# A change to a kernel

A Trainium2 kernel in raw Bass. Each change is traced through the code before it is run; then its result is given, and at the end why.

## The inputs

From the reference program:

~~~python
D_MODEL = 1024
BATCH = 1
SEQ = 512
DEPTH = 1
MEM_LEN = 256
RMS_EPS = 1e-6
SB_HEADS = 16
SB_HEAD_DIM = 64
SB_WIDTH = SB_HEADS * SB_HEAD_DIM
SB_BLOCK = 128
CONV_WIDTH = D_MODEL
CONV_K = 3
IN_COLS = 3 * SB_WIDTH + 3 * CONV_WIDTH + 2 * D_MODEL
IN_SPLITS = (SB_WIDTH, 2 * SB_WIDTH, 3 * SB_WIDTH,
             3 * SB_WIDTH + CONV_WIDTH, 3 * SB_WIDTH + 2 * CONV_WIDTH, 3 * SB_WIDTH + 3 * CONV_WIDTH,
             3 * SB_WIDTH + 3 * CONV_WIDTH + D_MODEL)
XATTN_HEADS = 4
XATTN_HEAD_DIM = D_MODEL // XATTN_HEADS
PEER_HEADS = 8
PEER_N_KEYS = 128
PEER_N_EXPERTS = PEER_N_KEYS * PEER_N_KEYS
PEER_KEY_DIM = 256
PEER_HALF = PEER_KEY_DIM // 2
PEER_TOPK = 16
PEER_TOKEN_CHUNK = 128
kernel_name = "hybrid_sb_shortconv_xmem_peer"
_drawn_inputs = setup_inputs
def setup_inputs(seed: int = 0) -> dict:
    key = jax.random.key(seed)
    ks = jax.random.split(key, 24)
    def w(k, shape, fan_in):
        return jax.random.normal(k, shape, jnp.float32) * (fan_in ** -0.5)
    def gain(k, shape):
        return 1.0 + 0.02 * jax.random.normal(k, shape, jnp.float32)
    L = DEPTH
    return {
        "x": jax.random.normal(ks[0], (BATCH, SEQ, D_MODEL), jnp.float32),
        "mem": jax.random.normal(ks[1], (BATCH, MEM_LEN, D_MODEL), jnp.float32),
        "norm_mix": gain(ks[2], (L, D_MODEL)),
        "w_in": w(ks[3], (L, D_MODEL, IN_COLS), D_MODEL),
        "conv_w": w(ks[4], (L, CONV_K, CONV_WIDTH), CONV_K),
        "w_branch_attn": w(ks[5], (L, SB_WIDTH, D_MODEL), SB_WIDTH),
        "w_branch_conv": w(ks[6], (L, CONV_WIDTH, D_MODEL), CONV_WIDTH),
        "w_out": w(ks[7], (L, D_MODEL, D_MODEL), D_MODEL),
        "norm_xattn": gain(ks[8], (L, D_MODEL)),
        "norm_mem": gain(ks[9], (L, D_MODEL)),
        "xattn_wq": w(ks[10], (L, D_MODEL, XATTN_HEADS * XATTN_HEAD_DIM), D_MODEL),
        "xattn_wk": w(ks[11], (L, D_MODEL, XATTN_HEADS * XATTN_HEAD_DIM), D_MODEL),
        "xattn_wv": w(ks[12], (L, D_MODEL, XATTN_HEADS * XATTN_HEAD_DIM), D_MODEL),
        "xattn_wo": w(ks[13], (L, XATTN_HEADS * XATTN_HEAD_DIM, D_MODEL), XATTN_HEADS * XATTN_HEAD_DIM),
        "norm_ffn": gain(ks[14], (L, D_MODEL)),
        "peer_w_query": w(ks[15], (L, D_MODEL, PEER_HEADS * PEER_KEY_DIM), D_MODEL),
        "peer_sub_keys": w(ks[16], (L, PEER_HEADS, 2, PEER_N_KEYS, PEER_HALF), PEER_HALF),
        "peer_u": w(ks[17], (L, PEER_N_EXPERTS, D_MODEL), D_MODEL),
        "peer_v": w(ks[18], (L, PEER_N_EXPERTS, D_MODEL), PEER_HEADS),
        "norm_final": gain(ks[19], (D_MODEL,)),
    }
def setup_inputs(seed=0):
    import zlib
    import numpy as np
    out = dict(_drawn_inputs(seed))
    spreads = {}
    factors = {'norm_xattn': 8.0, 'norm_mem': 6.338, 'norm_final': 8.047, 'norm_ffn': 8.0}
    for name, (base, spread) in spreads.items():
        noise = np.random.default_rng([zlib.crc32(name.encode()), seed]).standard_normal(out[name].shape)
        drawn = base * np.exp(spread * noise) if base else spread * noise
        out[name] = __import__('jax').numpy.asarray(drawn.astype(out[name].dtype))
    for name, factor in factors.items():
        out[name] = (out[name] * factor).astype(out[name].dtype)
    return out
~~~

## The kernel

This version passes the check below. Parts that the changes do not touch are left out, as marked.

~~~python
from contextlib import ExitStack
import concourse.bass as bass
from concourse import mybir
F32 = mybir.dt.float32
U32 = mybir.dt.uint32
F32R = mybir.dt.float32r
ALU = mybir.AluOpType
ACT = mybir.ActivationFunctionType
AX = mybir.AxisListType
P = 128
BANK = 512
EPS = 1e-6
GELU_C = 2.0 * 0.7978845608028654
GELU_FLOOR = -50.0
LOWEST = -3.0e38
KB = 1024
def build_trunk(nc, x, mem, norm_mix, w_in, conv_w, w_branch_attn, w_branch_conv, w_out,
                norm_xattn, norm_mem, xattn_wq, xattn_wk, xattn_wv, xattn_wo,
                norm_ffn, peer_w_query, peer_sub_keys, peer_u, peer_v, norm_final, out):
    D = x.shape[2]
    SEQ = x.shape[1]
    M = mem.shape[1]
    KT = D // P
    TT = SEQ // P
    SBH, DH = 16, 64
    XH, XD = 4, D // 4
    PH, NK, TOPK = peer_sub_keys.shape[1], peer_sub_keys.shape[3], 16
    CONVK = conv_w.shape[1]
    NROW = 3 * KT + CONVK * KT
    NQ = 2 * PH
    HT = 2
    HN = HT * P
    assert SBH * DH == D and (KT, TT, M // P, NK, TOPK, PH) == (8, 4, 2, 128, 16, 8)
    XSCALE = float(XD) ** -0.5
    def attention_units(h):
        units = []
        for p in range(SBH // 2):
# ... lines 38 to 45 left out
            if p:
                units += [("cj", h, 3 * p), ("cj", h, 3 * p + 1), ("c", h, a)]
            else:
                units += [("v", h, 1), ("c", h, a), ("cj", h, 0), ("cj", h, 1)]
            units += [("hi", h, b), ("lo", h, b), ("cjb", h, 3 * p + 1), ("cj", h, 3 * p + 2), ("wexp", h, a),
                      ("c", h, b), ("taken", h, 3 * p), ("taken", h, 3 * p + 1), ("wexp", h, b), ("cjb", h, 3 * p + 2)]
        return units + [("y", h, SBH // 2 - 1), ("yout", h, SBH // 2 - 1), ("taken", h, 3 * SBH // 2 - 1)]
    def front_units(h):
        units = [("param", h, 0)] if h == 0 else []
        if h == 0:
            units += [("n1a", h, i) for i in range(HT)]
        units += [("n1", h, i) for i in range(HT)]
        units += [("q", h, p) for p in range(4)] + [("k", h, p) for p in range(4)]
        units += [("v", h, 0)]
# ... lines 60 to 62 left out
        for p in range(4):
            units += [(kind, h, 2 * p + b) for kind in ("gc", "ga", "wc", "wa") for b in range(2)]
        memory = [("xk", h, p) for p in range(4)] if h == 0 else []
        values = [("xv", h, c) for c in range(2)] if h == 0 else []
        units += [("wo", h, 0), ("wo", h, 1), ("n2a", h, 0), ("wob", h, 1)] + memory[:1]
        units += [("n2", h, 0), ("n2a", h, 1)] + memory[1:2] + [("xq", h, 0), ("n2", h, 1)] + memory[2:]
        units += [("xqb", h, 0), ("xq", h, 1), ("s", h, 0), ("xq", h, 2), ("xq", h, 3)] + values[:1]
        units += [("s", h, 1)] + values[1:]
        for half in range(2):
            units += [("p", h, half)] + [("o", h, 4 * half + m) for m in range(4)]
        units += [("xo", h, 0), ("xo", h, 1), ("n3a", h, 0), ("xob", h, 1), ("n3", h, 0), ("n3a", h, 1)]
        units += [("pq", h, 0), ("n3", h, 1), ("pqb", h, 0)]
        units += [("pq", h, j) for j in range(1, PH - 2)]
        if h == 0:
            units += [("n1a", 1, i) for i in range(HT)]
        units += [("pq", h, j) for j in range(PH - 2, PH + 1)]
        return units
    FRONT = [front_units(h) for h in range(2)]
    def jobs_of(kind, n):
        if kind == "pq":
            return (2 * (n < PH) + 1) * (n > 0)
        if (kind, n) == ("xq", 0):
            return 0
        return {"param": 1, "n1": 2, "q": 2, "k": 2, "v": 2, "keys": 1, "memn": 2, "cj": 1, "gc": 1, "ga": 1, "wc": 1,
                "wa": 1, "wo": 2, "xk": 2, "n2": 2, "xq": 2, "xv": 2, "p": 2, "o": 1, "xo": 2,
                "n3": 2}.get(kind, 0)
    FIRST = {unit: n for n, unit in enumerate(u for u in FRONT[0] + FRONT[1] if u[0] in ("xq", "pq") and u[2] == 0)}
    NJB, JB0 = 3, 5
    JOB = {}
    count = 0
    for unit in FRONT[0] + FRONT[1]:
        JOB[unit] = count
        count += jobs_of(unit[0], unit[2])
    NJOBS = count
    RS = 6
    COLQ, COLK, COLV, COLX, COLB, COLC, COLGA, COLGC = (KT * n for n in range(8))
    w_in2 = w_in[0]
    PAIRED = {"q": (w_in2, COLQ), "k": (w_in2, COLK), "xk": (xattn_wk[0], 0), "xq": (xattn_wq[0], 0),
              "pq": (peer_w_query[0], 0)}
    SINGLE = {"gc": (w_in2, COLGC), "ga": (w_in2, COLGA), "wc": (w_branch_conv[0], 0), "wa": (w_branch_attn[0], 0)}
    BY_TOKENS = {"v": (w_in2, COLV), "wo": (w_out[0], 0), "xv": (xattn_wv[0], 0), "xo": (xattn_wo[0], 0)}
    LOADS = []
    CHUNK = {}
    def feature_loads(w2, col, closes):
        for a in range(2):
            LOADS.append((w2.rearrange("(k p) n -> p k n", p=P)[:, 4 * a:4 * a + 4, P * col:P * col + 2 * P], closes))
    def token_loads(w2, col, closes):
        for a in range(4):
            LOADS.append((w2.rearrange("(k p) n -> p k n", p=P)[:, 2 * a:2 * a + 2, P * col:P * col + BANK], closes))
    for unit in FRONT[0] + FRONT[1]:
        kind, h, n = unit
        CHUNK[unit] = len(LOADS)
        if kind in PAIRED and not (kind == "pq" and n == PH):
            feature_loads(PAIRED[kind][0], PAIRED[kind][1] + 2 * n,
                          ("first", 2 * FIRST[unit] + 2) if unit in FIRST else JOB[unit] + 1)
        elif kind in SINGLE:
            if n % 2 == 0:
                feature_loads(SINGLE[kind][0], SINGLE[kind][1] + n, JOB[(kind, h, n + 1)])
            else:
                CHUNK[unit] = CHUNK[(kind, h, n - 1)]
        elif kind == "cj":
            if n % 2 == 0:
                feature_loads(w_in2, (COLX, COLC, COLB)[n % 6 // 2] + 2 * (n // 6), JOB[(kind, h, n + 1)])
            else:
                CHUNK[unit] = CHUNK[(kind, h, n - 1)]
        elif kind in BY_TOKENS:
            token_loads(BY_TOKENS[kind][0], BY_TOKENS[kind][1] + 4 * n, JOB[unit] + 1)
    STEPS = TT * PH * TOPK
    HSTEPS = STEPS // 2
    GROUPS = TT * PH
    HG = GROUPS // 2
    URING, VRING, DRING, GRING, IRING = 8, 8, 8, 4, 8
    CHUNKS, BLOCKS = 64, 128
    def spread(first, last, count):
        return [HSTEPS + first + n * (last - first) // count for n in range(count)]
    T_SLOT = HSTEPS + 8
    CH_SLOT = spread(12, 46, 32) + spread(151, 177, 32)
    BLK_SLOT = spread(48, 149, 64) + spread(179, 260, 64)
    V_SLOT = (spread(24, 46, 22) + spread(48, 150, 14) + spread(151, 177, 84) + spread(179, 256, 110)
              + spread(256, 280, 26))
    V_AHEAD, DIAG_AHEAD, DIAG_BEHIND = 4, 2, 4
    END = V_SLOT[-1] + DIAG_BEHIND + 1
    ADD_SLOT = HSTEPS + 150
    LAST_ADD, LAST_NORMS = STEPS + 9, STEPS + 18
    FIN_SLOT = {2: HSTEPS + 225}
    V_OF, DIAG_OF, PAIR_OF = {}, {}, {}
    for m, slot in enumerate(V_SLOT):
        V_OF.setdefault(slot + V_AHEAD, []).append(m)
        DIAG_OF.setdefault(slot + (DIAG_BEHIND if slot >= STEPS - 16 else -DIAG_AHEAD), []).append(m)
        if m % 2:
            PAIR_OF.setdefault(slot, []).append(m - 1)
    V_LATE = next(m for m in range(HSTEPS) if V_SLOT[m] >= CH_SLOT[32])
    V_LAST = next(m for m in range(HSTEPS) if V_SLOT[m] + V_AHEAD >= STEPS + 6)
    V_PLACE = []
    ring = [("v", n, None) for n in range(6)]
    uses = {}
    for m in range(HSTEPS):
        if m == V_LATE:
            ring = [("v", n, None) for n in (6, 7)] + ring
        if m == V_LAST:
            ring = [("u", n, None) for n in range(URING)] + ring
        kind, n, before = ring.pop(0)
        uses[(kind, n)] = uses.get((kind, n), STEPS // URING if kind == "u" else 0) + 1
        V_PLACE.append((kind, n, uses[(kind, n)], before))
        ring.append((kind, n, m))
    def group(g):
        return (g // 2, g % 2, 0) if g < HG else ((g - HG) % PH, (g - HG) // PH, 1)
    COST = {"n1": 1, "q": 7, "k": 7, "v": 7, "z": 1, "c": 1.5, "y": 1, "cj": 2.2, "gc": 3.5, "ga": 3.5, "wc": 3.5,
            "wa": 3.5, "wo": 7, "wob": 3.5, "n2": 1, "xq": 7, "xqb": 3.5, "s": 1, "p": 1, "o": 1, "xo": 7, "xob": 3.5,
            "n3": 1, "pq": 7.5, "pqb": 3.5}
    def cost(unit):
        by_tile = unit[0] in ("wo", "xo") and unit[2] == 1 or unit[0] in ("xq", "pq") and unit[2] == 0
        return 3.5 if by_tile else COST.get(unit[0], 0)
    S_FIRST, S_LAST = 20, 253
    total = sum(cost(unit) for unit in FRONT[1])
    SLOT = {}
    seen = 0
    for unit in FRONT[1]:
        SLOT[unit] = S_FIRST + int((S_LAST - S_FIRST) * seen / total)
        seen += cost(unit)
    with ExitStack() as ctx:
        base = nc.sbuf_base
        base += -base % 32
        def at(name, shape, kb, dt=F32):
            return nc.alloc_sbuf_tensor_at(name, shape, dt, offset=base + int(kb * KB))
        def sem(name):
            return ctx.enter_context(nc.semaphore(name))
        hbuf = at("hbuf", [P, TT, D], 0)
        u_rows = at("u_rows", [P, URING, D], 16)
        mem_tok = at("mem_tok", [P, 2, D], 16)
        memT = at("memT", [P, KT, M], 24)
        keys_raw = at("keys_raw", [P, NQ, P], 32)
        mem_nb = at("mem_nb", [P, 2, D], 40)
        sc1 = at("sc1", [P, PH, HT, 2, NK], 48)
        rows = at("rows", [NROW, P], 48)
        xn1 = at("xn1", [P, HT, D], 64)
        v_rows = at("v_rows", [P, VRING, D], 48)
        kT = at("kT", [P, KT, SEQ], 72)
        sc2 = at("sc2", [P, HT, PH, 2, NK], 72)
        vbuf = at("vbuf", [P, TT, D], 88)
        xn2 = at("xn2", [P, HT, D], 88)
        g_ffn = at("g_ffn", [P, D], 96)
        hot_a = at("hot_a", [P, 16, P], 96)
        g_fin = at("g_fin", [P, D], 96)
        spb = [[at("spb_a", [P, 896], 104)] * 2, [at("spb_b0", [P, 384], 105.5), at("spb_b1", [P, 896], 48)]]
        sp_hi = at("sp_hi", [P, 896], 107.5, F32R)
        sp_lo = at("sp_lo", [P, 896], 111, F32R)
        wbuf_a = at("wbuf_a", [P, 896], 114.5)
        wbuf_b = [at("wbuf_b0", [P, 384], 116), at("wbuf_b1", [P, 896], 126), at("wbuf_b2", [P, 896], 72)]
        cxs = at("cxs", [P, 2, HN], 118)
        ytap = at("ytap", [P, 2, HN], 120)
        merged = at("merged", [P, KT, HN], 104)
        sgc = at("sgc", [P, 4, HN], 112)
        sga = at("sga", [P, 4, HN], 116)
        xnb = at("xnb", [P, HT, D], 104)
        xnc = at("xnc", [P, HT, D], 112)
        probs_tok = at("probs_tok", [P, HT, D], 108)
        q3 = at("q3", [P, 4, HN], 116)
        d_rows = at("d_rows", [P, 4, D], 104)
        e1T = at("e1T", [P, HT, P], 120)
        e2T = at("e2T", [P, HT, P], 121)
        yconv = at("yconv", [P, KT, HN], 122)
# ... lines 225 to 236 left out
        def tiny(name, shape, dt=F32):
            words = 1
            for s in shape[1:]:
                words *= s
            t = at(name, shape, small[0], dt)
            small[0] += (4 * words + -4 * words % 32) / KB
            return t
        ident = tiny("ident", [P, P])
        iota_a = at("iota_a", [P, P], small[0])
# ... lines 246 to 284 left out
        ps = ctx.enter_context(nc.psum_tensor("ps", [P, 8, BANK], F32))
# ... lines 286 to 349 left out
        def bank(job):
            return ps[:, JB0 + job % NJB, :]
        def wait_free(eng, job):
            if job >= NJB:
                eng.wait_ge(bank_free[job % NJB], job // NJB)
        def wait_job(eng, job):
            eng.wait_ge(bank_done[job % NJB], job // NJB + 1)
        def wait_taken(eng, job):
            eng.wait_ge(bank_free[job % NJB], job // NJB + 1)
        def done(job):
            return bank_done[job % NJB]
        def free(job):
            return bank_free[job % NJB]
        def wait_load(eng, n):
            eng.wait_ge(w_ready[n % RS], 16 * (n // RS + 1))
        def key_tiles(h):
            return 2 * h + 2
        def width(h, t):
            return HN if t <= 2 * h else P
        def span(h):
            return 256 * (2 * h + 1) + P
        def zbuf(h, hd):
            b = 2 * (hd % 2)
            if h == 0:
                return ps[:, b, 0:span(0)]
            return ps[:, b:b + 2, :].rearrange("p a n -> p (a n)")[:, 0:span(1)]
        def zcols(hd, t, lo, n):
            o = 256 * t + lo
            return ps[:, 2 * (hd % 2) + o // BANK, o % BANK:o % BANK + n]
        def ztiles(hd, t, lo, n):
            o = 256 * t % BANK
            return ps[:, 2 * (hd % 2) + 256 * t // BANK, o:o + BANK].rearrange("p (t c) -> p t c", t=2)[:, :, lo:lo + n]
        def spbuf(h, hd):
            return spb[hd % 2][h][:, 0:span(h)]
        def wbuf(h, hd):
            return wbuf_b[h * (1 + hd // (SBH // 2))] if hd % 2 else wbuf_a
        NORM = {}
# ... lines 387 to 394 left out
        XN = {u: n for n, u in enumerate([u for u in order_of_norms if u[0] in ("n1", "n2", "memn")])}
        SIG = {u: n for n, u in enumerate([u for u in FRONT[0] + FRONT[1] if u[0] in ("gc", "ga")])}
        def head(h, hd):
            return SBH * h + hd
        def pair(h, p):
            return SBH // 2 * h + p
        def v_row(m):
            return (v_rows if V_PLACE[m][0] == "v" else u_rows)[:, V_PLACE[m][1], :]
        def wait_row(eng, m):
            kind, place, count, _ = V_PLACE[m]
            eng.wait_ge((v_ready if kind == "v" else u_ready)[place], 16 * count)
        def wait_used(eng, m):
            eng.wait_ge(v_used, m // 2 + 1)
        def experts_of(g):
            return idx2[:, g - HG, :] if g >= HG else idx[:, g % IRING, :]
        @block.sync
        def _(sp):
            def wait_closed(eng, closes):
                if isinstance(closes, tuple):
                    eng.wait_ge(first_done, closes[1])
                else:
                    wait_job(eng, closes)
            def load(n):
                src, _ = LOADS[n]
                if n >= RS:
                    wait_closed(sp, LOADS[n - RS][1])
                k, cols_n = src.shape[1], src.shape[2]
                sp.dma_start(wring[:, n % RS, :].rearrange("p (k n) -> p k n", k=k), src).then_inc(w_ready[n % RS], 16)
# ... lines 423 to 451 left out
        def _(pool):
# ... lines 453 to 468 left out
            for n in range(V_SLOT[-1] + V_AHEAD + 1):
                if n == HSTEPS:
# ... lines 471 to 473 left out
                    pool.iota(iota_a[:, :], pattern=[[NK, NK]], base=0, channel_multiplier=0,
                              allow_small_or_imprecise_dtypes=True).then_inc(iotas, 1)
                    wait_job(pool, JOB[("xo", 1, 1)] + 1)
                    pool.tensor_tensor(ident64[:, :], ident[:, 0:P // 2], ident[:, P // 2:P],
                                       ALU.add).then_inc(iotas, 1)
# ... lines 479 to 503 left out
        def _(pe):
            pe.wait_ge(consts, 10)
            def transposes(job, tiles):
                wait_free(pe, job)
                for n, t in enumerate(tiles):
                    mm = pe.transpose(bank(job)[:, P * n:P * (n + 1)], t, ident[:, :])
                mm.then_inc(done(job), 1)
            def normed_transposes(unit, source):
                for half in range(2):
                    transposes(JOB[unit] + half, [source[:, P * k:P * (k + 1)] for k in range(4 * half, 4 * half + 4)])
            def feature_job(job, chunk, b, act, ks=range(KT)):
                if ks[0] == 0:
                    wait_free(pe, job)
                for k in ks:
                    if k % 4 == 0 and b == 0:
                        wait_load(pe, chunk + k // 4)
                    w = wring[:, (chunk + k // 4) % RS, :].rearrange("p (k n) -> p k n", k=4)
                    mm = pe.matmul(bank(job)[:, 0:HN], w[:, k % 4, P * b:P * (b + 1)], act[:, k, :],
                                   start=(k == 0), stop=(k == KT - 1))
                if ks[-1] == KT - 1:
                    mm.then_inc(done(job), 1)
            def token_jobs(job, chunk, act):
                for i in range(HT):
                    wait_free(pe, job + i)
                for k in range(KT):
                    if k % 2 == 0:
                        wait_load(pe, chunk + k // 2)
                    w = wring[:, (chunk + k // 2) % RS, :].rearrange("p (k n) -> p k n", k=2)
                    for i in range(HT):
                        mm = pe.matmul(bank(job + i), act[:, k, P * i:P * (i + 1)], w[:, k % 2, :],
                                       start=(k == 0), stop=(k == KT - 1))
                        if k == KT - 1:
                            mm.then_inc(done(job + i), 1)
            def first_jobs(unit, i):
                chunk = CHUNK[unit]
                for b in range(2):
                    for k in range(KT):
                        if k % 4 == 0 and b == 0 and i == 0:
                            wait_load(pe, chunk + k // 4)
                        w = wring[:, (chunk + k // 4) % RS, :].rearrange("p (k n) -> p k n", k=4)
                        mm = pe.matmul(ps[:, b, P * i:P * (i + 1)], w[:, k % 4, P * b:P * (b + 1)],
                                       xT[:, k, P * i:P * (i + 1)], start=(k == 0), stop=(k == KT - 1))
                    if i == HT - 1:
                        mm.then_inc(first_done, 1)
            def token_job(job, chunk, act, i):
                wait_free(pe, job + i)
                for k in range(KT):
                    if k % 2 == 0 and i == 0:
                        wait_load(pe, chunk + k // 2)
                    w = wring[:, (chunk + k // 2) % RS, :].rearrange("p (k n) -> p k n", k=2)
                    mm = pe.matmul(bank(job + i), act[:, k, P * i:P * (i + 1)], w[:, k % 2, :],
                                   start=(k == 0), stop=(k == KT - 1))
                mm.then_inc(done(job + i), 1)
            def scores_of_pair(h, p):
                pe.wait_ge(wt_done, 2 * pair(h, p))
                for t in range(key_tiles(h)):
                    n = width(h, t)
                    for b in range(2):
                        r = DH * b
                        pe.matmul(zcols(b, t, 0, n), kT[r:r + DH, p, P * t:P * (t + 1)], qT[r:r + DH, p, HN - n:HN],
                                  start=(t % 2 == 0), stop=False, skip_group_check=True)
                for b in range(2):
                    mm = pe.matmul(ztiles(b, 2 * h, 0, P), ident_r[:, :], nmask_r[:, :].unsqueeze(1).to_broadcast([P, 2, P]),
                                   start=False, stop=False, skip_group_check=True)
                mm.then_inc(z_done, 1)
# ... lines 569 to 603 left out
            def cross_scores(half):
                for i in range(HT):
                    for hh in range(2):
                        for k in range(2):
                            kt = 2 * (2 * half + hh) + k
                            mm = pe.matmul(ps[:, 2 - 2 * half + i, M * hh:M * (hh + 1)], qT[:, kt, P * i:P * (i + 1)],
                                           memk[:, kt, :], start=(k == 0), stop=(k == 1))
                    mm.then_inc(s_done, 1)
            def key_scores(job, j):
                wait_free(pe, job)
                for c in range(2):
                    if j:
                        wait_taken(pe, JOB[("pq", *half_of[job], j)] + c)
                    else:
                        pe.wait_ge(first_taken, 2 * FIRST[("pq", *half_of[job], 0)] + 2)
                    for i in range(HT):
                        mm = pe.matmul(bank(job)[:, P * (2 * i + c):P * (2 * i + c + 1)],
                                       q3[:, 2 * (j % 2) + c, P * i:P * (i + 1)], keysT[:, 2 * j + c, :],
                                       start=True, stop=True)
                mm.then_inc(done(job), 1)
            half_of = {}
            def front(unit):
# ... lines 626 to 642 left out
                elif unit in FIRST or kind in ("xqb", "pqb"):
                    i = 1 if kind in ("xqb", "pqb") else 0
                    for b in range(2):
                        wait_taken(pe, JOB[("n2" if kind[0] == "x" else "n3", h, i)] + b)
                    first_jobs((kind[:2], h, 0), i)
                elif kind in ("q", "k", "xq", "xk"):
# ... lines 649 to 690 left out
                elif kind == "s":
                    pe.wait_ge(first_taken, 2 * FIRST[("xq", h, 0)] + 2)
                    for p in ((1,), (2, 3))[n]:
                        for b in range(2):
                            wait_taken(pe, JOB[("xq", h, p)] + b)
                    cross_scores(n)
                elif kind == "p":
# ... lines 698 to 734 left out
            def table_transposes():
                pe.wait_ge(wgt_rdy, HG)
                for b in range(NJB):
                    wait_taken(pe, NJOBS - 1 - b)
                for i in range(HT):
                    for c in range(2):
                        pe.transpose(ps[:, 6, P * (2 * i + c):P * (2 * i + c + 1)], e12[:, i, c, :], ident[:, :])
                for i in range(HT):
                    mm = pe.transpose(ps[:, 7, P * i:P * (i + 1)], wst[:, i, :], ident[:, :])
                mm.then_inc(t_done, 1)
# ... lines 745 to 758 left out
            def dense_block(j):
                if j % 64 == 0:
                    pe.wait_ge(wb_out, CHUNKS // 2 * (j // 64 + 1))
                pe.wait_ge(d_ready[j % 4], 16 * (j // 4 + 1))
                for i in range(HT):
                    for c in range(2):
                        mm = pe.matmul(ps[:, 4 + 2 * i + c, :], gates[:, j % 64, P * i:P * (i + 1)],
                                       d_rows[:, j % 4, BANK * c:BANK * (c + 1)],
                                       start=(j % 64 == 0), stop=(j % 64 == 63))
                mm.then_inc(d_used, 1)
# ... lines 769 to 784 left out
        def _(act):
# ... lines 786 to 790 left out
            def inverse_rms(unit, src, sink):
                n = NORM[unit]
                act.activation(sink, src, ACT.Square, scale=float(D) ** -0.5,
                               accum_out=ms[:, n:n + 1]).then_inc(sq_done, 1)
                act.wait_ge(sq_done, n + 1)
                act.activation(rms[:, n:n + 1], ms[:, n:n + 1], ACT.Ln, bias=eps_c[:, :]).then_inc(lr_done, 1)
                act.wait_ge(lr_done, n + 1)
                act.activation(rms[:, n:n + 1], rms[:, n:n + 1], ACT.Exp, scale=-0.5).then_inc(rms_done, 1)
            def normed(unit, src, to):
                n = NORM[unit]
                act.wait_ge(rms_done, n + 1)
                act.activation(to, src, ACT.Copy, scale=rms[:, n:n + 1]).then_inc(xn_done, 1)
            def take(job, to, n=HN, scale=1.0):
                wait_job(act, job)
                act.activation(to, bank(job)[:, 0:n], ACT.Copy, scale=scale).then_inc(free(job), 1)
            def sigmoid(unit, to, last_reader, count):
                job, n = JOB[unit], SIG[unit]
                if count:
                    act.wait_ge(last_reader, count)
                wait_job(act, job)
                act.activation(to, bank(job)[:, 0:HN], ACT.Exp, scale=-1.0).then_inc(free(job), 1)
                wait_taken(act, job)
                act.activation(to, to, ACT.Ln, bias=1.0).then_inc(sg_step, 1)
                act.wait_ge(sg_step, n + 1)
                act.activation(to, to, ACT.Exp, scale=-1.0).then_inc(sg_done, 1)
            def front(unit):
# ... lines 817 to 819 left out
                if kind == "n1a":
# ... lines 821 to 823 left out
                    inverse_rms(("n1", h, n), hbuf[:, tile, :], xnb[:, n, :])
                    normed(("n1", h, n), hbuf[:, tile, :], xnb[:, n, :])
                elif kind == "n2a":
                    for c in range(2):
                        wait_taken(act, JOB[("wo", h, c)] + n)
                    inverse_rms(("n2", h, n), hbuf[:, tile, :], xnc[:, n, :])
                    normed(("n2", h, n), hbuf[:, tile, :], xnc[:, n, :])
                elif kind == "n3a":
                    for c in range(2):
                        wait_taken(act, JOB[("xo", h, c)] + n)
                    inverse_rms(("n3", h, n), hbuf[:, tile, :], xnb[:, n, :])
                elif kind == "memn":
                    act.wait_ge(mem_in, 16)
                    inverse_rms(unit, mem_tok[:, n, :], mem_nb[:, n, :])
                    normed(unit, mem_tok[:, n, :], mem_nb[:, n, :])
                elif kind == "q":
                    for b in range(2):
                        take(job + b, qT[:, 2 * n + b, :], scale=float(DH) ** -0.5)
                elif kind in ("xqb", "pqb"):
                    m = 2 * FIRST[(kind[:2], h, 0)]
                    for b in range(2):
                        act.wait_ge(first_done, m + b + 1)
                        act.activation((qT if kind == "xqb" else q3)[:, b, :], ps[:, b, 0:HN],
                                       ACT.Copy).then_inc(first_taken, 1)
                elif kind == "xq":
                    if n:
                        for b in range(2):
# ... lines 851 to 857 left out
                elif kind == "v":
                    if n == 0 and h:
                        act.wait_ge(x3_done, HT)
                    for i in range(HT):
# ... lines 862 to 892 left out
                elif kind == "taken":
                    m = 2 * (n // 6) + n % 2
                    if n % 6 // 2 == 0:
                        if n >= 6:
                            wait_taken(act, JOB[("cj", h, n - 4)])
                        take(JOB[("cj", h, n)], cxs[:, m % 2, :])
                elif kind == "gc":
                    if n == 0:
                        act.wait_ge(y_done, SBH // 2 * (h + 1))
                    sigmoid(unit, sgc[:, n % 4, :], mg_half, 8 * h + n - 3 if n >= 4 else 0)
                elif kind == "ga":
                    sigmoid(unit, sga[:, n % 4, :], mg_done, 8 * h + n - 3 if n >= 4 else 0)
                elif kind == "s":
# ... lines 906 to 919 left out
                elif kind == "o":
                    take(job, qT[:, n, :])
                elif kind == "pq":
                    if 0 < n < PH:
                        for b in range(2):
                            take(job + b, q3[:, 2 * (n % 2) + b, :])
                    if n:
                        j = job + 2 * (n < PH)
                        wait_job(act, j)
                        act.activation(sc2[:, :, n - 1, :, :] if h else sc1[:, n - 1, :, :, :],
                                       bank(j).rearrange("p (i c n) -> p i c n", i=HT, c=2),
                                       ACT.Copy).then_inc(free(j), 1)
            def gate_exp(g):
                act.wait_ge(best_rdy, g + 1)
                act.activation(gate_e[:, g % GRING, :], best[:, g % GRING, :], ACT.Exp,
                               bias=neg_best[:, g % GRING:g % GRING + 1],
                               accum_out=gate_s[:, g % GRING:g % GRING + 1]).then_inc(gate_rdy, 1)
            def gelu_exp(g):
                act.wait_ge(gl_done, 7 * g + 4)
                act.activation(gl[:, 2, :], gl[:, 1, :], ACT.Exp, scale=-GELU_C).then_inc(gle_done, 1)
            def diagonal(m):
                g, e = m // TOPK, m % TOPK
                if e == 0:
                    act.wait_ge(wgt_rdy, HG + g + 1)
                if m == 0:
                    act.wait_ge(iotas, 3)
                if m >= DRING:
                    act.wait_ge(v_used, (m - DRING) // 2 + 1)
                act.activation(diag[:, m % DRING, :], ident64[:, :], ACT.Copy,
                               scale=wgt[:, g, e:e + 1]).then_inc(diag_rdy, 1)
            def take_tables():
                act.wait_ge(t_done, 1)
                for c, to in enumerate((e1T, e2T)):
                    act.activation(to[:, :, :], ps[:, 6, :].rearrange("p (i c t) -> p i c t", i=HT, c=2)[:, :, c, :],
                                   ACT.Copy).then_inc(t_out, 1)
                act.activation(wT[:, :, :], ps[:, 7, 0:HN].rearrange("p (i t) -> p i t", i=HT),
                               ACT.Copy).then_inc(t_out, 1)
            def take_gates(ch):
                act.wait_ge(wb_done, ch + 1)
                if ch == CHUNKS // 2:
                    act.wait_ge(d_used, 64)
                t = 8 * (ch % 32)
                act.activation(gates[:, :, t:t + 8].rearrange("p b t -> p t b"),
                               ps[:, 4 + ch % 4, :].rearrange("p (t b) -> p t b", t=8), ACT.Copy).then_inc(wb_out, 1)
            def finish_norm(t):
                h, i = t // HT, t % HT
                if h == 0:
                    act.wait_ge(hdense, HT + i + 1)
                else:
                    act.wait_ge(hadd, 2 * (i + 1))
                inverse_rms(("fin", h, i), hbuf[:, t, :], xn2[:, 0, :])
            for unit in FRONT[0]:
                front(unit)
            gate_exp(0)
            gate_exp(1)
            rest = list(FRONT[1])
            for tau in range(END):
                while rest and SLOT[rest[0]] <= tau:
                    front(rest.pop(0))
                g, e = tau // TOPK, tau % TOPK
                if e == 5 and 0 < g <= GROUPS:
                    gelu_exp(g - 1)
                if e == 13 and g + 2 < GROUPS:
                    gate_exp(g + 2)
                if tau == T_SLOT + 1:
                    take_tables()
                for m in DIAG_OF.get(tau, []):
                    diagonal(m)
                for ch in range(CHUNKS):
                    if CH_SLOT[ch] + 1 == tau:
                        take_gates(ch)
                if tau == FIN_SLOT[2] + 1:
                    finish_norm(2)
                if tau == LAST_NORMS:
                    finish_norm(0)
                    finish_norm(1)
            finish_norm(3)
        @block.vector
        def _(dve):
            dve.memset(u_pad[:, :, :], 0.0).then_inc(pads, 1)
            dve.wait_ge(pads, 1)
            def take_normed(job, i, to, g0):
                for half in range(2):
                    j = job + half
                    wait_job(dve, j)
                    src = bank(j).rearrange("p (k t) -> p k t", k=4)
                    dst = to[:, 4 * half:4 * half + 4, P * i:P * (i + 1)]
                    if g0 is None:
                        dve.tensor_copy(dst, src).then_inc(free(j), 1)
                    else:
                        gain = cols[:, g0 + 4 * half:g0 + 4 * half + 4].unsqueeze(2).to_broadcast([P, 4, P])
                        dve.tensor_tensor(dst, src, gain, ALU.mult).then_inc(free(j), 1)
            taps_done = [0]
            def convolve(h, job, m):
                b = m % 2
                xjob = JOB[("cj", h, 6 * (m // 2) + b)]
                wait_job(dve, job)
                wait_taken(dve, xjob)
                if h:
                    dve.tensor_copy(u_pad[:, b, 0:CONVK - 1], utail[:, m, :])
                dve.tensor_tensor(u_pad[:, b, CONVK - 1:], bank(job)[:, 0:HN], cxs[:, b, :],
                                  ALU.mult).then_inc(free(job), 1)
                wait_taken(dve, job)
                if h == 0:
                    dve.tensor_copy(utail[:, m, :], u_pad[:, b, HN:HN + CONVK - 1])
                for c in range(CONVK):
# ... lines 1026 to 1034 left out
            def front(unit):
# ... lines 1036 to 1038 left out
                if kind == "param":
                    wait_job(dve, job)
                    dve.tensor_copy(cols[:, :], bank(job)[:, 0:NROW]).then_inc(free(job), 1)
                    wait_taken(dve, job)
                elif kind == "n1":
                    if h and n == 0:
                        wait_job(dve, JOB[("pq", 0, PH - 1)] + 1)
                    take_normed(job, n, xT, 0)
                elif kind == "n2":
                    take_normed(job, n, xT, KT)
                elif kind == "memn":
                    take_normed(job, n, memT, 2 * KT)
                elif kind == "n3":
                    take_normed(job, n, xT, None)
                elif kind == "keys":
# ... lines 1054 to 1064 left out
                elif kind == "taken":
                    m = 2 * (n // 6) + n % 2
                    job = JOB[("cj", h, n)]
                    if n % 6 // 2 == 1:
                        convolve(h, job, m)
                    elif n % 6 // 2 == 2:
                        wait_job(dve, job)
                        dve.wait_ge(cu_done, taps_done[0])
                        dve.tensor_tensor(yconv[:, m, :], bank(job)[:, 0:HN], ytap[:, m % 2, :],
                                          ALU.mult).then_inc(free(job), 1)
                elif kind == "wc":
                    wait_job(dve, job)
                    dve.wait_ge(sg_done, SIG[("gc", h, n)] + 1)
                    dve.tensor_tensor(merged[:, n, :], bank(job)[:, 0:HN], sgc[:, n % 4, :],
                                      ALU.mult).then_inc(free(job), 1)
                    dve.wait_ge(free(job), job // NJB + 1)
                    dve.sem_inc(mg_half, 1)
                elif kind == "wa":
                    wait_job(dve, job)
                    dve.wait_ge(sg_done, SIG[("ga", h, n)] + 1)
                    dve.tensor_tensor(sga[:, n % 4, :], bank(job)[:, 0:HN], sga[:, n % 4, :],
                                      ALU.mult).then_inc(free(job), 1)
                    wait_taken(dve, job)
                    dve.tensor_tensor(merged[:, n, :], merged[:, n, :], sga[:, n % 4, :], ALU.add).then_inc(mg_done, 1)
                elif kind in ("wo", "xo", "wob", "xob"):
                    job = JOB[(kind[:2], h, n)]
                    for i in ((0, 1), (0,), (1,))[n + (kind in ("wob", "xob"))]:
                        wait_job(dve, job + i)
                        hh = hbuf[:, HT * h + i, BANK * n:BANK * (n + 1)]
# ... lines 1094 to 1117 left out
            def norm_tile(h, i):
                n = NORM[("n3", h, i)]
                if i == 0:
                    dve.wait_ge(gffn_in, 16 * (h + 1))
                dve.wait_ge(rms_done, n + 1)
                dve.scalar_tensor_tensor(out=(xn2 if h else xn1)[:, i, :], in0=hbuf[:, HT * h + i, :],
                                         scalar=rms[:, n:n + 1], in1=g_ffn[:, :], op0=ALU.mult,
                                         op1=ALU.mult).then_inc(x3_done, 1)
            tk_n = [0]
            def after(ins):
                ins.then_inc(tk, 1)
                tk_n[0] += 1
                return tk_n[0]
            def select(g):
                hd, i, h = group(g)
                r = g % GRING
                src = sc2[:, i, hd, :, :] if h else sc1[:, hd, i, :, :]
                wait_taken(dve, JOB[("pq", h, hd + 1)] + 2 * (hd + 1 < PH))
                t = [0, 0]
                for b in (0, 8):
# ... lines 1138 to 1208 left out
            def dot(n):
                g, e = n // TOPK, n % TOPK
                hd, i, h = group(g)
                dve.wait_ge(u_ready[n % URING], 16 * (n // URING + 1))
                u = u_rows[:, n % URING, :]
                dve.tensor_tensor_reduce(out=u, in0=u, in1=(xn2 if h else xn1)[:, i, :], scale=1.0, scalar=0.0,
                                         op0=ALU.mult, op1=ALU.add,
                                         accum_out=dots[:, g % GRING, e:e + 1]).then_inc(u_used, 1)
            def gelu(g, part):
                hd, i, h = group(g)
                r = g % GRING
                a = dots[:, r, :]
                n = 7 * g
                if part == 0:
                    dve.wait_ge(u_used, TOPK * (g + 1))
                    dve.tensor_tensor(gl[:, 0, :], a, a, ALU.mult).then_inc(gl_done, 1)
                elif part == 1:
                    dve.wait_ge(gl_done, n + 1)
                    dve.tensor_scalar(gl[:, 0, :], gl[:, 0, :], 0.044715, 1.0, ALU.mult, ALU.add).then_inc(gl_done, 1)
                elif part == 2:
                    dve.wait_ge(gl_done, n + 2)
                    dve.tensor_tensor(gl[:, 1, :], gl[:, 0, :], a, ALU.mult).then_inc(gl_done, 1)
                elif part == 3:
                    dve.wait_ge(gl_done, n + 3)
                    dve.tensor_scalar(gl[:, 1, :], gl[:, 1, :], GELU_FLOOR, None, ALU.max).then_inc(gl_done, 1)
                elif part == 4:
                    dve.wait_ge(gate_rdy, g + 1)
                    dve.tensor_tensor(gl[:, 3, :], a, gate_e[:, r, :], ALU.mult)
                    dve.reciprocal(gate_r[:, g % 2:g % 2 + 1], gate_s[:, r:r + 1]).then_inc(gl_done, 1)
                elif part == 5:
                    dve.wait_ge(gle_done, g + 1)
                    dve.tensor_scalar(gl[:, 2, :], gl[:, 2, :], 1.0, None, ALU.add).then_inc(gl_done, 1)
                elif part == 6:
                    dve.wait_ge(gl_done, n + 6)
                    dve.reciprocal(gl[:, 2, :], gl[:, 2, :]).then_inc(gl_done, 1)
                elif part == 7:
                    dve.wait_ge(gl_done, n + 7)
                    if h == 0:
                        dve.scalar_tensor_tensor(out=wst[:, i, TOPK * hd:TOPK * (hd + 1)], in0=gl[:, 3, :],
                                                 scalar=gate_r[:, g % 2:g % 2 + 1], in1=gl[:, 2, :],
                                                 op0=ALU.mult, op1=ALU.mult).then_inc(wgt_rdy, 1)
                    else:
                        for odd, p0, turn in ((0, slice(0, P), 0), (1, slice(0, 64), 64), (1, slice(64, P), -64)):
                            to, a3, a2 = (t[:, k, :].rearrange("p (e two) -> p e two", two=2)[:, :, odd]
                                          for t, k in ((wgt, g - HG), (gl, 3), (gl, 2)))
                            ins = dve.scalar_tensor_tensor(out=to[p0.start + turn:p0.stop + turn, :], in0=a3[p0, :],
                                                           scalar=gate_r[p0, g % 2:g % 2 + 1], in1=a2[p0, :],
                                                           op0=ALU.mult, op1=ALU.mult)
                        ins.then_inc(wgt_rdy, 1)
# ... lines 1258 to 1272 left out
                dve.wait_ge(hot_half, ch + 1)
                dve.tensor_tensor(hot_b[:, ch % 2, :, :], hot_b[:, ch % 2, :, :],
                                  wT[:, i, o:o + 8].unsqueeze(2).to_broadcast([P, 8, 64]),
                                  ALU.mult).then_inc(hot_rdy, 1)
            def add_experts(i):
                dve.wait_ge(v_used, HSTEPS // 4 * (i + 1))
                hh = hbuf[:, HT + i, :]
                for r in range(2):
                    if r:
                        dve.wait_ge(hadd, 2 * i + 1)
                    dve.tensor_tensor(hh, ps[:, 2 * r:2 * r + 2, :].rearrange("p c n -> p (c n)"), hh,
                                      ALU.add).then_inc(hadd, 1)
            def add_dense(part):
                dve.wait_ge(d_used, BLOCKS // 2 * (part + 1))
                for i in range(HT):
                    hh = hbuf[:, i, :]
                    dve.tensor_tensor(hh, ps[:, 4 + 2 * i:6 + 2 * i, :].rearrange("p c n -> p (c n)"), hh,
                                      ALU.add).then_inc(hdense, 1)
            def finish(t):
                n = NORM[("fin", t // HT, t % HT)]
                dve.wait_ge(gfin_in, 16)
                dve.wait_ge(rms_done, n + 1)
                dve.scalar_tensor_tensor(out=hbuf[:, t, :], in0=hbuf[:, t, :], scalar=rms[:, n:n + 1], in1=g_fin[:, :],
                                         op0=ALU.mult, op1=ALU.mult).then_inc(fin_done, 1)
            def dense_layers(unit):
                front(unit)
            for unit in FRONT[0]:
                dense_layers(unit)
            dve.wait_ge(consts, 10)
            for g in range(2):
                for _ in select(g):
                    pass
            rest = list(FRONT[1])
            ahead = None
            for tau in range(END + 1):
                while rest and SLOT[rest[0]] <= tau:
                    dense_layers(rest.pop(0))
                g, e = tau // TOPK, tau % TOPK
                if tau < STEPS:
                    dot(tau)
                if 0 < g <= GROUPS and e < 8:
                    gelu(g - 1, e)
                if e == 0 and g + 2 < GROUPS:
                    ahead = select(g + 2)
                if ahead is not None and (next(ahead, "end") == "end" or next(ahead, "end") == "end"):
                    ahead = None
                for ch in range(CHUNKS):
                    if CH_SLOT[ch] == tau:
                        one_hots(ch)
                if tau == V_SLOT[HSTEPS // 2 - 1] + 1:
                    add_experts(0)
                if tau == ADD_SLOT:
                    add_dense(0)
                if tau == FIN_SLOT[2] + 2:
                    finish(2)
                if tau == LAST_ADD:
                    add_dense(1)
            finish(0)
            finish(1)
            add_experts(1)
            finish(3)
_INS = ["x", "mem", "norm_mix", "w_in", "conv_w", "w_branch_attn", "w_branch_conv", "w_out", "norm_xattn", "norm_mem",
        "xattn_wq", "xattn_wk", "xattn_wv", "xattn_wo", "norm_ffn", "peer_w_query", "peer_sub_keys", "peer_u",
        "peer_v", "norm_final"]
def kernel(**inputs):
    import numpy as _np
    import concourse.bacc as _bacc
    from concourse import mybir as _mybir
    from concourse.bass_utils import run_bass_kernel_spmd as _run
    nc = _bacc.Bacc("TRN2", target_bir_lowering=False, num_devices=1)
    arrays, args = {}, []
    for name in _INS:
        a = _np.ascontiguousarray(inputs[name])
        arrays[f"in_{name}_dram"] = a
        args.append(nc.dram_tensor(f"in_{name}_dram", a.shape, _mybir.dt.from_np(a.dtype), kind="ExternalInput").ap())
    shape = inputs["x"].shape
    args.append(nc.dram_tensor("out_0_dram", shape, _mybir.dt.float32, kind="ExternalOutput").ap())
    build_trunk(nc, *args)
    r = _run(nc, [arrays], core_ids=[0])
    return r.results[0]["out_0_dram"]
~~~

## The check

Each version is built for the chip and then run in the instruction-level simulator with its race detector on. The run must end, and the outputs must be finite and agree with the reference within bounds. A version can fail by a data race, a semaphore race, a deadlock, NaN or inf, wrong values, a read of memory that it has not written, or a refusal by the build. The simulator fills memory that was never written with NaN and refuses most reads of bytes that still belong to an earlier tile.

## Change 1, to the kernel above

~~~diff
--- before.py
+++ after.py
@@ -167,19 +167,20 @@
         ring.append((kind, n, m))
     def group(g):
         return (g // 2, g % 2, 0) if g < HG else ((g - HG) % PH, (g - HG) // PH, 1)
-    COST = {"n1": 1, "q": 7, "k": 7, "v": 7, "z": 1, "c": 1.5, "y": 1, "cj": 2.2, "gc": 3.5, "ga": 3.5, "wc": 3.5,
-            "wa": 3.5, "wo": 7, "wob": 3.5, "n2": 1, "xq": 7, "xqb": 3.5, "s": 1, "p": 1, "o": 1, "xo": 7, "xob": 3.5,
-            "n3": 1, "pq": 7.5, "pqb": 3.5}
-    def cost(unit):
-        by_tile = unit[0] in ("wo", "xo") and unit[2] == 1 or unit[0] in ("xq", "pq") and unit[2] == 0
-        return 3.5 if by_tile else COST.get(unit[0], 0)
-    S_FIRST, S_LAST = 20, 253
-    total = sum(cost(unit) for unit in FRONT[1])
-    SLOT = {}
-    seen = 0
-    for unit in FRONT[1]:
-        SLOT[unit] = S_FIRST + int((S_LAST - S_FIRST) * seen / total)
-        seen += cost(unit)
+    PLACES = [23, 24, 24, 24, 24, 24, 24, 24, 24, 24, 24, 24, 24, 69, 69, 69, 71, 71, 71, 71, 71, 71, 71, 71, 74, 74,
+              74, 74, 74, 74, 74, 74, 74, 74, 74, 74, 83, 83, 83, 83, 83, 83, 83, 83, 83, 83, 83, 83, 84, 84, 84, 84,
+              84, 84, 84, 84, 84, 84, 84, 84, 87, 87, 87, 87, 87, 88, 88, 88, 88, 88, 88, 88, 89, 89, 89, 89, 89, 89,
+              89, 89, 89, 89, 89, 89, 96, 96, 96, 96, 96, 96, 96, 96, 96, 96, 96, 96, 97, 97, 97, 97, 97, 97, 97, 97,
+              97, 97, 97, 97, 100, 100, 100, 100, 100, 101, 101, 101, 101, 101, 101, 101, 102, 102, 102, 102, 102,
+              102, 102, 102, 102, 102, 102, 102, 107, 107, 107, 107, 107, 107, 107, 107, 107, 107, 107, 107, 109,
+              109, 109, 109, 109, 109, 109, 109, 109, 109, 109, 109, 113, 113, 113, 113, 113, 114, 114, 114, 114,
+              114, 114, 114, 115, 115, 115, 115, 115, 115, 115, 115, 115, 115, 115, 115, 120, 120, 120, 120, 120,
+              120, 120, 120, 120, 120, 120, 120, 121, 121, 121, 121, 121, 121, 121, 121, 121, 121, 121, 122, 122,
+              122, 122, 122, 133, 134, 136, 137, 137, 137, 137, 137, 147, 148, 150, 151, 151, 151, 151, 151, 161,
+              162, 164, 165, 165, 165, 165, 165, 174, 176, 178, 179, 186, 191, 191, 194, 194, 194, 194, 196, 196,
+              196, 203, 203, 203, 212, 212, 212, 212, 212, 212, 212, 212, 212, 212, 212, 226, 229, 230, 231, 231,
+              231, 231, 233, 233, 233, 233, 233, 233, 233, 233, 233, 233]
+    SLOT = dict(zip(FRONT[1], PLACES))
     with ExitStack() as ctx:
         base = nc.sbuf_base
         base += -base % 32
~~~

### Trace

1. The diff has one hunk. It removes `COST`, `cost`, `S_FIRST, S_LAST = 20, 253`, `total`, and the loop that filled `SLOT`. It adds a literal list `PLACES` and `SLOT = dict(zip(FRONT[1], PLACES))`. No buffer, bank, semaphore, wait or shape changes. What changes is the value of tau at which each unit of `FRONT[1]` is issued, in every engine stream that reads `SLOT`: printed for Activation and for Vector.

2. Names and constants. `STEPS = TT * PH * TOPK` = 4*8*16 = 512, `HSTEPS` = 256, `GROUPS` = 32, `HG` = 16. The removed names `COST`, `cost`, `S_FIRST`, `S_LAST`, `total` and `seen` appear nowhere else in the printed code. `PLACES` is a new plain Python name. No waits are removed with the block.

3. Does the list line up with `FRONT[1]`? Part of `front_units` and `attention_units` is left out, so the full length cannot be formed, but the tail is printed. For h = 1, from `("wo", 1, 0)` onward:
   - wo0, wo1, n2a0, wob1, n2 0, n2a1, xq0, n2 1 (8 units)
   - xqb0, xq1, s0, xq2, xq3, s1 (6)
   - p0, o0 to o3, p1, o4 to o7 (10)
   - xo0, xo1, n3a0, xob1, n3 0, n3a1 (6)
   - pq0, n3 1, pqb0 (3)
   - pq1 to pq8 (8)

   That is 41 units. The `h == 0` insertions are absent.

4. The list's tail, counted from its end: ten 233, four 231, then 230, 229, 226 (17 so far), eleven 212 (28), three 203 (31), three 196 (34), four 194 (38), two 191 (40), 186 (41). Matched from the end, wo0 sits at 186. The eleven 212s fall on s1, p0, o0 to o3, p1, o4 to o7, which is exactly eleven units. Then xo0 is 226, xo1 229, n3a0 230, xob1, n3 0, n3a1 and pq0 are 231, and n3 1, pqb0 and pq1 to pq8 are 233. The groups fit the unit kinds.

5. Are the entries non-decreasing? 23, 24, 69, 71, 74, 83, 84, 87 and on up to 233 never fall. The loop `while rest and SLOT[rest[0]] <= tau` issues in list order in any case, so order within a stream is kept. Job numbers come from `JOB`, which the diff does not touch, so the bank rotation over banks 5, 6 and 7 and its counts stay as before.

6. The first trips. At tau 0 to 22 no second-half unit is issued. At tau = 23 the first `n1` is taken. It needs xT free: `wait_job(dve, JOB[("pq", 0, PH - 1)] + 1)`. That job belongs to `FRONT[0]`, which Vector and Activation issue before their tau loops. This wait closes whatever the slot is.

7. A middle trip. At tau = 212 Activation and Vector issue their parts of s1 through o7. Expert dots go on with `dot(tau)`, which reads `xn1` for the first half. The units wait on jobs with `wait_job` and `wait_taken`, so more units in one slot cause delay but no missing order. `xn2` for h = 1 is written in `norm_tile`, and its first dot reader is at tau 256. A last slot of 233 leaves room there.

8. The reverse direction: does anything fixed to tau need a second-half unit that is now later? In the Vector loop, `if e == 0 and g + 2 < GROUPS: ahead = select(g + 2)`. At tau = 224, g = 14 and e = 0, so `select(16)` is created. `group(16)` takes the second arm: (0 % 8, 0 // 8, 1) = (hd 0, i 0, h 1).

9. `select` is a generator. The next line, `next(ahead, "end")`, starts it in the same trip. Before its `for b in (0, 8)` loop it issues `wait_taken(dve, JOB[("pq", h, hd + 1)] + 2 * (hd + 1 < PH))`, which is the third job of `("pq", 1, 1)`. That is the copy of scores into `sc2`, made by Activation in its `pq` branch. Later lines of `select` are left out, but this wait stands in front of them.

10. Before that line, at tau = 224, Vector has run `while rest and SLOT[rest[0]] <= tau`. Units up to 212 are done. `("xo", 1, 0)` at 226, `("xob", 1, 1)` at 231 and the `n3` units at 231 and 233 are still in `rest`. Question: can the pq1 job be taken without them?

11. On PE, `first_jobs` for pq0 follows `wait_taken(pe, JOB[("n2" if kind[0] == "x" else "n3", h, i)] + b)`. The increment for an n3 job is made only by Vector, in `take_normed(job, n, xT, None)` with `.then_inc(free(j), 1)`. That code is queued behind tau 224. Earlier still, the branch `elif kind in ("wo", "xo", "wob", "xob")` on Vector waits on the xo jobs, and Activation's `n3a` waits `wait_taken(act, JOB[("xo", h, c)] + n)`.

12. Could another increment satisfy the count? `wait_taken` asks for `bank_free[job % NJB] >= job // NJB + 1`, so every earlier job of that bank must have been freed too. The n3 and xo jobs precede pq1 in `JOB`. `wait_free` holds PE's reuse of a bank until the earlier user has been taken, so no later increment can fill in. The third pq1 job is `key_scores`, which also needs q3 values made from xT after n3.

13. Would the old formula have met this? With the removed costs, the printed and inferable units total near 414. The eight last pq units cost 60, so pq1 falls near 253 - 233*60/414 = 219, and n3 1 a little before. Both precede 224, so Vector had issued its own n3 work before waiting. The new list puts that work at 231 and 233.

14. Does the unseen list length alter this? For n3 1 to land at 224 or lower, the alignment would have to slide by fifteen or more entries, against the exact fit of steps 3 and 4. A check on the gates: 32 gate units precede wo0. The entries 174, 176, 178, 179 are the last wc and wa, then 161 to 165, 147 to 151 and 133 to 137 repeat in eights, with four 122s at the front. The fit holds.

15. Other places. Table and dense phases start at `T_SLOT` = 264, after 233. `table_transposes` waits for the last `NJB` jobs. No PSUM or SBUF race arises there from a different slot.

16. Weighing. One fault stands: at tau 224 the Vector queue waits for a copy that needs Vector instructions queued at 226, 231 and 233 of the same in-order queue. The Trainium skill (PSUM page) states that the VectorE queue is strict FIFO, so the later instructions cannot pass the wait. The cycle is met on every schedule. The forecast is a deadlock.

Verdict before the run: it deadlocks (chance of passing: 3 in 100).

### Result

The version deadlocked.

~~~text
DeadlockException: Deadlock detected!
simulate(): machine quiescent with 50 timeline(s) still parked — deadlock:
  core 0 I-11295: parked on SemWait { wait: SyncWait { sync_type: semaphore, id: 180, ant_name: Some("gl_done"), wait_mode: sem_ge_imm, wait_value: Some(95), wait_reg: None }, receive_overhead_ns: 8 }
  core 0 I-14236: parked on SemWait { wait: SyncWait { sync_type: semaphore, id: 103, ant_name: Some("bank_free0"), wait_mode: sem_ge_imm, wait_value: Some(92), wait_reg: None }, receive_overhead_ns: 7 }
  core 0 I-1880: parked on SemWait { wait: SyncWait { sync_type: semaphore, id: 177, ant_name: Some("u_used"), wait_mode: sem_ge_imm, wait_value: Some(226), wait_reg: None }, receive_overhead_ns: 8 }
[cut]
~~~

## Trying a fix

Steps 8 to 13 and 16 found this fault. `gl_done` 95 is 7*13+4, from `gelu_exp(13)` at tau 229; `u_used` 226 needs `dot(225)`; `bank_free0` 92 names job 273, likely the pq1 scores. The message is cut. The units through pq1 need slots before 224.

~~~diff
--- before.py
+++ after.py
@@ -181,4 +181,5 @@
               196, 203, 203, 203, 212, 212, 212, 212, 212, 212, 212, 212, 212, 212, 212, 226, 229, 230, 231, 231,
               231, 231, 233, 233, 233, 233, 233, 233, 233, 233, 233, 233]
+    PLACES[-17:-7] = [218, 220, 221, 222, 222, 222, 222, 223, 223, 223]
     SLOT = dict(zip(FRONT[1], PLACES))
     with ExitStack() as ctx:
~~~

Vector and Activation now issue every unit from xo0 through pq1 by tau 223, before `select(16)` at 224 and `gelu_exp(13)` at 229. `select(17)` at 240 still follows pq2 at 233. The list keeps its length and stays non-decreasing. The remaining risk is the alignment with left-out units, or a lookahead hidden in left-out lines; the old formula already placed pq1 near 219, which makes both unlikely. Chance of passing: 92 in 100.

The patched version passed the check.

The run confirms that the cycle is gone and that no race or wrong value shows in the simulator; the patched version was not run on a chip. It cures the fault with no wait added, and gives up the change's slots for the ten units from xo0 to pq1. The same values could stand in the literal `PLACES`. "need slots before 224" is too strict: `SLOT[rest[0]] <= tau` runs ahead of `select(16)`, so by the printed Vector and Activation loops 224 serves; the TensorE loop is left out, and that slot was not run. That job 273 is the pq1 scores was a guess that rests on left-out units.

## Why change 1 failed

The rule is in-order issue: a wait holds everything behind it in its own queue, so any work of that same queue on which the wait depends, directly or through other engines, must be issued first. The Trainium skill's PSUM page calls the VectorE queue strict FIFO, so a chip would hang too. Before the change only the numbers of the cost formula kept this order; nothing in the printed code ties `SLOT` to the tau at which `select` starts.

The trace in hindsight. The forecast was right, and by the right cause. Steps 8 to 11 decided it. Step 14 is false in "slide by fifteen or more entries": n3 1 is tenth from the end and the last 212 is eighteenth, so a slide of eight suffices; the exact fit of the tail still stands. Step 16's "queued at 226, 231 and 233" leaves out xo1 at 229, as does step 10's list. Steps 13 and 14 rest partly on inferred or left-out units. The patched version moves only ten entries, counted from the list's end, and passes, which supports the alignment and the reading that the first wait of `select` blocks at 224.

To carry over. When issue slots of interleaved streams are replaced by a literal table, match its entries to the units and check that each wait tied to a fixed slot comes after that same engine's own work on which the awaited job depends.
